# A change to a kernel

A Trainium2 kernel in raw Bass. Each change is traced through the code before it is run; then its result is given, and at the end why.

## The inputs

From the reference program:

~~~python
D_MODEL = 1024
BATCH = 1
SEQ = 512
DEPTH = 2
N_MIXERS = 2
N_RWKV_LAYERS = (DEPTH + N_MIXERS - 1) // N_MIXERS
N_DIFF_LAYERS = DEPTH // N_MIXERS
NORM_EPS = 1e-6
RW_HEAD = 64
RW_HEADS = D_MODEL // RW_HEAD
RW_WIDTH = RW_HEADS * RW_HEAD
RW_N_PROJ = 4
RW_N_MIX = 6
DECAY_LORA = max(32, int(round(1.8 * D_MODEL ** 0.5 / 32)) * 32)
ICLR_LORA = max(32, int(round(1.8 * D_MODEL ** 0.5 / 32)) * 32)
GN_EPS = 64e-5
DA_HEADS = 8
DA_QK_DIM = D_MODEL // DA_HEADS // 2
DA_V_DIM = 2 * DA_QK_DIM
DA_WIDTH = DA_HEADS * DA_V_DIM
DA_SUBLN_EPS = 1e-5
ROPE_THETA = 10000.0
Q_BLOCK = 128
PLE_DIM = 256
N_A_LAYERS = DEPTH // 2
N_B_LAYERS = DEPTH - N_A_LAYERS
CONV_WIDTH = 3
N_HEADS = 8
HEAD_DIM = 64
ATT_WIDTH = N_HEADS * HEAD_DIM
RMS_EPS = 1e-6
_drawn_inputs = setup_inputs
def setup_inputs(seed=0):
    out = dict(first_inputs(seed))
    for name, value in second_inputs(seed + 1).items():
        if name != "x":
            out[name + "_2"] = value
    return out
def setup_inputs(seed=0):
    import zlib
    import numpy as np
    out = dict(_drawn_inputs(seed))
    spreads = {}
    factors = {'rw_w1': 8.0,
     'rw_w2': 8.0,
     'rw_ln_b': 4.214,
     'da_lq1': 5.644,
     'da_lk1': 8.0,
     'da_lq2': 4.533,
     'da_lk2': 7.668,
     'pe_norm': 3.185,
     'norm_kv_2': 8.0,
     'norm_b_2': 7.831,
     'norm_f_2': 2.868}
    for name, (base, spread) in spreads.items():
        noise = np.random.default_rng([zlib.crc32(name.encode()), seed]).standard_normal(out[name].shape)
        drawn = base * np.exp(spread * noise) if base else spread * noise
        out[name] = __import__('jax').numpy.asarray(drawn.astype(out[name].dtype))
    for name, factor in factors.items():
        out[name] = (out[name] * factor).astype(out[name].dtype)
    return out
~~~

## The kernel

This version passes the check below. Parts that the changes do not touch are left out, as marked.

~~~python
import math
from contextlib import ExitStack
import numpy as np
import concourse.bass as bass
from concourse import mybir
P = 128
F32 = mybir.dt.float32
F32R = mybir.dt.float32r
ALU = mybir.AluOpType
ACT = mybir.ActivationFunctionType
AX = mybir.AxisListType
TOK = 512
DM = 1024
NT = DM // P
# ... lines 15 to 18 left out
BL = CH // 2
# ... lines 20 to 41 left out
def constant_tables():
# ... lines 43 to 52 left out
    low_part = np.arange(P) % BL >= BL // 2
    eps = np.tile(np.array([NORM_EPS, GN_EPS, SUB_EPS, 1.0]), (P, 1))
    eps = np.concatenate([eps, np.where(low_part, -1.0, 1.0)[:, None], low_part[:, None]], axis=1)
# ... lines 56 to 81 left out
RUN_K, RUN_R, RUN_V, RUN_GATE = (4, 16), (12, 24), (20, 32), (28, 40)
RUN_RWO, RUN_PE0 = (36, 48), (44, 56)
RUN_DA, RUN_DG = (52, 64), (76, 88)
RUN_DAO, RUN_PE1 = (84, 96), (92, 104)
RUN_CC, RUN_CX, RUN_CB, RUN_CG = (100, 112), (108, 120), (116, 128), (124, 136)
RUN_CO, RUN_SB, RUN_BO = (132, 144), (140, 152), (156, 168)
# ... lines 88 to 98 left out
class Clock:
    def __init__(self, eng, sem):
        self.eng, self.sem, self.n, self.trip = eng, sem, 0, None
    def enter(self, trip, per_trip):
        self.trip, self.per, self.start = trip, per_trip, self.n
    def leave(self, trips):
        assert self.n - self.start == self.per, (self.n - self.start, self.per)
        self.n = self.start + trips * self.per
        self.trip = None
    def step(self, ins):
        ins.then_inc(self.sem, 1)
        self.n += 1
        self.eng.wait_ge(self.sem, self.n if self.trip is None else self.trip * self.per + self.n)
# ... lines 112 to 122 left out
def emit(nc, ctx, a, out):
# ... lines 124 to 140 left out
    WRAW = resident("w_raw", [P, 4, NT, P])
    WHI = resident("w_hi", [P, 2, NT, P], F32R)
    WLO = resident("w_lo", [P, 2, NT, P], F32R)
# ... lines 144 to 185 left out
    XA, UV, SV0, TRI0 = phase([("x_a", [P, NT, 2, CH]), ("uv", [P, NT, 2, CH]), ("sv0", [P, NT, 2, CH]),
                               ("blocks0", [P, 2, NT, CH])], tail_at)
    SVX = (SV0, SV1)
    TURNED = WRAW[:, 2].rearrange("p k n -> p (k n)")
# ... lines 190 to 193 left out
    SP = ACC[:, :].rearrange("p (j t) -> p j t", t=CH)
# ... lines 195 to 222 left out
    def sem(name):
        if name not in made:
            made[name] = ctx.enter_context(nc.semaphore(name))
        return made[name]
# ... lines 227 to 235 left out
        return (KEEP[:, :], MV[:, 5, :], MV[:, 6, :], MV[:, 7, :],
                RKS[:, :].bitcast(F32), KEEP[:, :], TMP[:, 2, :], TMP[:, 3, :])[j]
    D_PLE = dram("d_ple", [2, NT, P, TOK])
    D_BV = dram("d_bonus_v", [NT, P, TOK])
    D_XT = dram("d_x", [NT, P, TOK])
    D_A, D_T = (dram("d_" + n, [NC, NT, 2, CH, CH]) for n in ("a", "t"))
    D_TT = dram("d_turned", [NC, NT, 2, BL, BL])
    def cst(name):
        lo, hi = CONST_COLS[name]
        return CST[:, lo:hi]
    IDENT, ONES = cst("ident"), cst("ones")
    HEADPICK = cst("head_pick").rearrange("p (b m) -> p b m", b=2)
    PICK = cst("pick").rearrange("p (b m) -> p b m", b=2)
    eps_at = CONST_COLS["eps"][0]
    SIGN, IS_LOW = (CST[:, eps_at + n:eps_at + n + 1] for n in (4, 5))
    def eps(n):
        return CST[:, eps_at + n:eps_at + n + 1]
    def prm(g, j=0):
        c = g * NT + j
        return PRM[:, c:c + 1] if isinstance(c, int) else PRM[:, bass.ds(c, 1)]
    block = ctx.enter_context(nc.Block())
    def outs_after(g):
        return 4 * (g + 1) if g < 4 else g + 13 if g < 156 else 168 + 2 * (g - 155)
    @block.sync
    def _(sp):
        def weights(tensor, g0, groups, col0=0, width=P, kt=NT):
            src = tensor.rearrange("(k p) n -> p k n", p=P)
            def four(trip):
                for u in range(4):
                    if g0 >= 4:
                        sp.wait_ge(sem("lo_done"), trip * 4 + (g0 + u - 3))
                    cols = bass.ds((trip * 4 + u) * width + col0, width)
                    dst = WRAW[:, u].rearrange("p k n -> p (k n)").rearrange("p (k n) -> p k n", k=kt)
                    sp.dma_start(dst, src[:, :, cols]).then_inc(sem(f"w_landed{u}"), 16)
            if groups == 1:
                four(0)
            else:
                with sp.Fori(0, groups) as trip:
                    four(trip)
        sp.dma_start(CST[:, 0:FIRST_CONSTS], a["consts"][:, 0:FIRST_CONSTS]).then_inc(sem("x_in0"), 16)
        for t in range(TT):
            sp.dma_start(XROWS[:, t, :], a["x"][0, t * P:(t + 1) * P, :]).then_inc(sem(f"x_in{t}"), 16)
        for layer in range(2):
            sp.dma_start(PROWS[:, layer, :, :], a["p"][layer, 0].rearrange("(t p) d -> p t d", p=P)
                         ).then_inc(sem(f"p_in{layer}"), 16)
            for u in range(2):
                dst = WRAW[:, 2 * layer + u].rearrange("p k n -> p (k n)").rearrange("p (k n) -> p k n", k=2)
                src = a["pe_w_proj"][layer].rearrange("(k p) n -> p k n", p=P)
                sp.dma_start(dst, src[:, :, u * TOK:(u + 1) * TOK]).then_inc(sem(f"w_landed{2 * layer + u}"), 16)
        sp.dma_start(CST[:, FIRST_CONSTS:], a["consts"][:, FIRST_CONSTS:]).then_inc(sem("tables_in"), 16)
        sp.dma_start(KEEP[:, :], a["keep"]).then_inc(sem("tables_in"), 16)
        sp.dma_start(SPREADH[:, :, :], a["spread_heads"]).then_inc(sem("tables_in"), 16)
        win = a["rw_w_in"][0]
        src = win.rearrange("(k p) n -> p k n", p=P)
        def rw_weights(first, last):
            for s in range(first, last):
                g = RUN_K[0] + s
                block_at = (1, 0, 2, 3)[s // NT] * NT + s % NT
                sp.wait_ge(sem("lo_done"), g - 3)
                sp.dma_start(WRAW[:, g % 4], src[:, :, block_at * P:(block_at + 1) * P]).then_inc(sem(f"w_landed{g % 4}"), 16)
        def store_ple(first, last):
            for n in range(first, last):
                if n < PLE_ACT:
                    sp.wait_ge(sem("ple_kept"), n + 1)
                else:
                    sp.wait_ge(sem("bank_free"), n + 1 - PLE_ACT)
                sp.dma_start(D_PLE[n // 8, n % 8], PLEOUT[:, n % 4, :]).then_inc(sem(f"ple_out{n % 4}"), 16)
        rw_weights(0, 2)
        store_ple(0, 4)
        rw_weights(2, 3)
        store_ple(4, 8)
        rw_weights(3, 4)
        store_ple(8, 12)
        sp.wait_ge(sem("xt_done"), len(DVE_TILES))
        sp.wait_ge(sem("xt_kept"), len(ACT_TILES))
        sp.dma_start(D_XT.rearrange("j p t -> p j t"), XT[:, :, :]).then_inc(sem("x_spilled"), 16)
        store_ple(12, 16)
        sp.wait_ge(sem("x_spilled"), 16)
        sp.wait_ge(sem("h_done"), NT)
        for n, name in enumerate(("rw_w1", "rw_a1")):
            sp.dma_start(LW1[:, n], a[name][0].rearrange("(k p) n -> p k n", p=P)).then_inc(sem("lora_in"), 16)
        for n, name in enumerate(("rw_w2", "rw_a2")):
            sp.dma_start(LW2[n * CH:(n + 1) * CH, :], a[name][0]).then_inc(sem("lora_in"), 16)
        rw_weights(4, 2 * NT - 2)
        to_a = D_A.rearrange("(m p) j h s t -> p j h s m t", p=2)
        for j in range(NT):
            rw_weights(2 * NT - 2 + j, 2 * NT - 1 + j)
            sp.wait_ge(sem("a_kept"), j + 1)
            nas = SQ[:, j % 2, :].rearrange("p (h m t) -> p h m t", h=2, t=CH)
            for q in range(2):
                for h in range(2):
                    sp.dma_start(to_a[q, j, h], nas[q * CH:(q + 1) * CH, h]).then_inc(sem(f"a_out{j % 2}"), 16)
        for par in range(2):
            sp.wait_ge(sem(f"a_out{par}"), 16 * 4 * (NT // 2))
        sp.wait_ge(sem("mix_done"), 4 * NT)
        prob = PROB[:, :, :].rearrange("p b e -> p (b e)")[:, 0:CH * CH]
        sp.dma_start(prob, D_A.rearrange("c j h s t -> (c j h) (s t)")).then_inc(sem("prob_in"), 16)
        rw_weights(3 * NT - 2, 4 * NT)
        out_src = a["rw_w_out"][0].rearrange("(k p) n -> p k n", p=P)
        def out_weights(first, last):
            for u in range(first, last):
                sp.wait_ge(sem("lo_done"), RUN_RWO[0] + u - 3)
                sp.dma_start(WRAW[:, u], out_src[:, :, u * P:(u + 1) * P]).then_inc(sem(f"w_landed{u}"), 16)
        out_weights(0, 2)
        solved, turned = D_T.rearrange("c j h s t -> (c j h) (s t)"), D_TT.rearrange("c j h k s -> (c j h) (k s)")
        head = 2 * NT * 2
        def load_blocks(first, last):
            for c in range(first, last):
                for hp in (slice(0, CH), slice(CH, P)):
                    sp.dma_start(blocks_of(hp, c, slice(0, CH)), D_T[c, :, hp.start // CH].rearrange("j s t -> s j t")
                                 ).then_inc(sem(f"blocks_in{c // 4}"), 16)
        def load_turned(pair):
            sp.wait_ge(sem("corner_mm"), 2 * pair - 1)
            for n in range(2):
                for h in range(2):
                    sp.dma_start(TRT[block_rows(h, 0), n], D_TT[2 * pair + n, :, h].rearrange("j k s -> k j s")
                                 ).then_inc(sem("turned_in"), 16)
        sp.wait_ge(sem("inverse_done"), 1)
        sp.dma_start(solved[0:head], prob[0:head]).then_inc(sem("first_out"), 16)
        sp.wait_ge(sem("inverse_done"), 2)
        sp.dma_start(turned[0:head], TURNED[0:head, :]).then_inc(sem("first_out"), 16)
        sp.wait_ge(sem("first_out"), 32)
# ... lines 358 to 368 left out
        sp.wait_ge(sem("v_placed"), 2 * 2 * NC)
        sp.dma_start(XT[:, :, :], D_XT.rearrange("j p t -> p j t")).then_inc(sem("x_spilled"), 16)
        sp.wait_ge(sem("y_even"), 2 * NC)
        sp.wait_ge(sem("y_odd"), 2 * NC)
        sp.dma_start(BVT[:, :, :], D_BV.rearrange("j p t -> p j t")).then_inc(sem("gn_in"), 16)
        sp.dma_start(SPREADH2[:, :, :], a["spread_heads"]).then_inc(sem("gn_in"), 16)
        weights(a["rw_w_out"][0], RUN_RWO[0] + 4, 1, DM // 2)
        weights(a["pe_w_gate"][0], RUN_PE0[0], 1)
        sp.wait_ge(sem("act_ready"), A_RWO + NT)
        sp.dma_start(PP[:, :, :], D_PLE[0].rearrange("j p t -> p j t")).then_inc(sem("pp_in"), 16)
        sp.dma_start(ROPE[:, :, :], a["rope_table"]).then_inc(sem("da_in"), 16)
        sp.dma_start(SPREAD[:, :, :], a["spread_rows"]).then_inc(sem("da_in"), 16)
        for n, name in enumerate(("da_lq1", "da_lk1", "da_lq2", "da_lk2")):
            sp.dma_start(LQ[:, n, :], a[name].to_broadcast([P, CH])).then_inc(sem("da_in"), 16)
        weights(a["pe_w_gate"][0], RUN_PE0[0] + 4, 1, DM // 2)
        win = a["da_w_in"][0]
        src = win.rearrange("(k p) n -> p k n", p=P)
        for i in range(4 * NT):
            block_at = (i % 3) * NT + i // 3 if i < 3 * NT else i
            g = RUN_DA[0] + i
            sp.wait_ge(sem("lo_done"), g - 3)
            sp.dma_start(WRAW[:, g % 4], src[:, :, block_at * P:(block_at + 1) * P]).then_inc(sem(f"w_landed{g % 4}"), 16)
        weights(a["da_w_out"][0], RUN_DAO[0], 2)
        weights(a["pe_w_gate"][1], RUN_PE1[0], 1)
        sp.wait_ge(sem("act_ready"), A_DAO + NT)
        sp.dma_start(PP[:, :, :], D_PLE[1].rearrange("j p t -> p j t")).then_inc(sem("pp_in"), 16)
        weights(a["pe_w_gate"][1], RUN_PE1[0] + 4, 1, DM // 2)
        win = a["w_in_a_2"][0]
        weights(win, RUN_CC[0], 2, 1 * DM)
        weights(win, RUN_CX[0], 2, 2 * DM)
        weights(win, RUN_CB[0], 2, 0)
        weights(win, RUN_CG[0], 2, 3 * DM)
        weights(a["w_out_a_2"][0], RUN_CO[0], 2)
        kv, qg = (w.rearrange("(k p) n -> p k n", p=P) for w in (a["w_kv_2"], a["w_in_b_2"][0]))
        half = HT4 * P
        for i, (kind, pair) in enumerate(SB_SLOTS):
            g = RUN_SB[0] + i
            src, col = {"k": (kv, 0), "v": (kv, half), "q": (qg, 0), "g": (qg, half)}[kind]
            sp.wait_ge(sem("lo_done"), g - 3)
            sp.dma_start(WRAW[:, g % 4], src[:, :, col + pair * P:col + (pair + 1) * P]).then_inc(sem(f"w_landed{g % 4}"), 16)
        weights(a["w_out_b_2"][0], RUN_BO[0], 1, 0, 2 * P, HT4)
        for t in range(TT):
            sp.wait_ge(sem("rows_scaled"), t + 1)
            sp.dma_start(out[0, t * P:(t + 1) * P, 0:TOK], OROWS[:, t, 0:TOK]).then_inc(sem("stored"), 16)
            sp.wait_ge(sem("rows_out"), TT + t + 1)
            sp.dma_start(out[0, t * P:(t + 1) * P, TOK:DM], OROWS[:, t, TOK:DM]).then_inc(sem("stored"), 16)
        sp.wait_ge(sem("stored"), 2 * 16 * TT)
    @block.gpsimd
    def _(pool):
        def low_part(slot, u):
            pool.wait_ge(sem("hi_done"), slot + (u + 1))
            for half in range(2):
                ks = slice(half * HALF, (half + 1) * HALF)
                m = pool.tensor_tensor(WLO[:, u % 2, ks], WRAW[:, u, ks], WHI[:, u % 2, ks].bitcast(F32), ALU.subtract)
            m.then_inc(sem("lo_done"), 1)
        def low_parts(g0, groups):
# ... lines 425 to 431 stand in the diff
        def place_kt(c):
            if c:
                pool.wait_ge(sem("w_mm"), c)
            for h, hp in enumerate((low, up)):
                pool.tensor_copy(XA[hp, :, h, :], KRX[hp, 0, :, chunk(c)]).then_inc(sem("kt_placed"), 1)
                pool.wait_ge(sem("kt_placed"), 2 * c + h + 1)
        def place_v(dst, n):
            for h, hp in enumerate((up, low)):
                pool.tensor_copy(dst(hp, h), VS[hp, n // 2, :, :]).then_inc(sem("v_placed"), 1)
                pool.wait_ge(sem("v_placed"), 2 * n + h + 1)
        def in_sv(c):
            return lambda hp, h: SVX[c % 2][hp, :, h, :]
        def in_uv(hp, h):
            return UV[hp, :, h, :]
        def decay_of(c, width):
            return PC[:, c, :].unsqueeze(2).to_broadcast([P, NT, width])
        def scale_nk(c):
            if c:
                pool.wait_ge(sem("rows_mm"), 2 * c)
            pool.tensor_tensor(NKP, NKX[:, :, :, chunk(c)].rearrange("p n j t -> p j n t"),
                               PC[:, c, :].unsqueeze(2).unsqueeze(3).to_broadcast([P, NT, 2, CH]), ALU.mult
                               ).then_inc(sem("nk_scaled"), 1)
            pool.wait_ge(sem("nk_scaled"), c + 1)
        def scale_state(c):
            pool.wait_ge(sem("state_done"), 2 * c)
            for h, hp in enumerate((low, up)):
                pool.tensor_tensor(SP[hp], SVX[c % 2][hp, :, h, :], decay_of(c, CH)[hp], ALU.mult).then_inc(sem("state_scaled"), 1)
                pool.wait_ge(sem("state_scaled"), 2 * (c - 1) + h + 1)
        for par in range(2):
            pool.wait_ge(sem(f"a_out{par}"), 16 * 4 * (NT // 2))
        scale_nk(0)
        pool.wait_ge(sem("state_zero"), 1)
        place_kt(0)
        pool.wait_ge(sem("v_stacked"), 4 * NT)
        place_v(in_sv(0), 0)
        low_part(RUN_RWO[0], 0)
        scale_nk(1)
        pool.wait_ge(sem("bonus_v"), NT)
        place_v(in_uv, 1)
        for c in range(NC - 1):
            if c:
                scale_state(c)
            place_kt(c + 1)
            if c == 0:
                pool.wait_ge(sem("prob_in"), 48)
            place_v(in_sv(c + 1), 2 * c + 2)
            if c == 0:
                low_part(RUN_RWO[0], 1)
            if c + 3 < NC:
                scale_nk(c + 2)
            pool.wait_ge(sem("yx_mm"), c + 1)
            place_v(in_uv, 2 * c + 3)
        for u in range(2, 4):
            low_part(RUN_RWO[0], u)
        low_parts(RUN_RWO[0] + 4, (SLOTS - RUN_RWO[0]) // 4 - 1)
    @block.tensor
    def _(pe):
        def split_product(dst, g_slot, block_at, k_act, first, last, buf=0):
            hi, lo = block_at(WHI[:, g_slot]), block_at(WLO[:, g_slot])
            a_hi, a_lo = ACTS[buf]
            pe.matmul(dst, hi, a_lo[:, k_act, :], start=first, stop=False)
# ... lines 493 to 526 left out
                if t == TT - 1:
                    m.then_inc(sem("x_turned"), 1)
        pe.wait_ge(sem("prm_in"), 16 * PRM_DMAS)
        pe.transpose(BANK[6][:, 0:P], PRMROWS[:, 0, :], IDENT)
        rest = PARAM_ROWS - P
        pe.transpose(BANK[6][:, P:P + rest], PRMROWS[0:rest, 1, :], IDENT[0:rest, 0:rest]).then_inc(sem("rows_turned"), 1)
        pe.wait_ge(sem("norm_stat"), 2)
        rstd_rows(BANK[7], 0).then_inc(sem("norm_spread"), 1)
        for j, name in ((6, "xt_kept"), (7, "xt_done")):
            pe.wait_ge(sem(name), 1)
            turn_four(BANK[j - 6], [XROWS[:, t, j * P:(j + 1) * P] for t in range(TT)]).then_inc(sem("x_turned"), 1)
        for layer in range(2):
            pe.wait_ge(sem(f"p_in{layer}"), 16)
            for k, (name, n) in enumerate(((("xt_kept", 3), ("xt_done", 3)), (("small_done", 1), ("rstd_kept", 1)))[layer]):
                pe.wait_ge(sem(name), n)
                turn_four(BANK[4 + 2 * layer + k], [PROWS[:, layer, t, k * P:(k + 1) * P] for t in range(TT)]
                          ).then_inc(sem("rows_turned"), 1)
        for g in range(4):
            for m in range(4):
                n = 4 * g + m
                if m == 0:
                    pe.wait_ge(sem("lo_done"), g + 1)
                if n >= 4:
                    pe.wait_ge(sem("ple_kept"), n - 3)
                elif n < 2:
                    pe.wait_ge(sem("xt_kept"), 4 + n)
                else:
                    pe.wait_ge(sem("xt_done"), 2)
                for k in range(2):
                    if n in (0, 8):
                        pe.wait_ge(sem("small_done"), 2 + 2 * (g // 2) + k + 1)
                    def at_block(w, k=k, m=m):
                        return w.rearrange("p k n -> p (k n)")[:, k * TOK + m * P:k * TOK + (m + 1) * P]
                    last = split_product(BANK[m], g % 2, at_block, 4 + 2 * (g // 2) + k, k == 0, k == 1, 1)
                last.then_inc(sem("mm_done"), 1)
        def head_sum(bank, src, j):
            c, b = j % 4, j // 4
            return pe.matmul(bank[c * BL:(c + 1) * BL, :], HEADPICK[:, b, :], src, start=(b == 0), stop=(b == 1),
                             skip_group_check=True, tile_position=(0, c * BL))
        def head_spread(bank, rows, parts, j):
            c, b = j % 4, j // 4
            rows_ = slice(c * BL, (c + 1) * BL)
            return pe.matmul(bank, rows[rows_, b, :], parts[rows_, :], start=True, stop=True, tile_position=(c * BL, 0))
        kept = (("bank_free", 0), ("kk_squared", 0), ("r_kept", NT), ("v_kept", 2 * NT), ("gate_kept", 3 * NT))
        def rw_slot(s, middle=None):
            run, j = divmod(s, NT)
            pe.wait_ge(sem("lo_done"), RUN_K[0] + s + 1)
            name, first = kept[(s - 4) // NT + 1] if s >= 4 else kept[0]
            pe.wait_ge(sem(name), s - 3 - first if s >= 4 else s + 1)
            for k in range(NT):
                if j == 0:
                    pe.wait_ge(sem("act_ready"), A_K + NT * run + k + 1)
                last = split_product(BANK[s % 4], s % 2, lambda w, k=k: w[:, k, :], k, k == 0, k == NT - 1)
                if j == NT - 1 and k < NT - 1:
                    last.then_inc(sem("a_free"), 1)
                if k == 3 and middle is not None:
                    middle()
            last.then_inc(sem("mm_done"), 1)
        low, up = slice(0, CH), slice(CH, P)
        def lora_in(k):
            for n, (mix, rows_) in enumerate(((MIXW, low), (MIXA, up))):
                m = pe.matmul(BANK[6][rows_, :], LW1[:, n, k, :], mix[:, k, :], start=(k == 0), stop=(k == NT - 1),
                              skip_group_check=True)
            m.then_inc(sem("lora_mm"), 1)
        def lora_out(j):
            if j == 0:
                pe.wait_ge(sem("lora_act"), 2)
            else:
# ... lines 595 to 814 left out
        pe.wait_ge(sem("y_odd"), 2 * NC)
        center = cst("center")
        def gn_sums(b):
            pe.wait_ge(sem("gn_squared"), 4 * b + 4)
            for j in range(4 * b, 4 * b + 4):
                m = head_sum(BANK[6], GSQ[:, j, :], j)
            m.then_inc(sem("gn_mm"), 1)
        for j in range(NT):
            if j == NT - 1:
                gn_sums(0)
                pe.wait_ge(sem("gn_kept"), 1)
            pe.matmul(gn_bank(j), center, YT[:, j, :], start=True, stop=True).then_inc(sem("gn_center"), 1)
        gn_sums(1)
        pe.wait_ge(sem("gn_kept"), NT)
        pe.wait_ge(sem("gn_rstd"), 2)
        for j in range(NT):
            if j >= 4:
                pe.wait_ge(sem("gn_scaled"), j - 3)
            head_spread(BANK[4 + j % 4], SPREADHR2, RKC2, j).then_inc(sem("gn_bcast"), 1)
        def whole_slot(run, j, a0, buf, middle=None):
            g, n = run[0] + j, run[1] + j
            pe.wait_ge(sem("lo_done"), g + 1)
            if run == RUN_DAO and j < 3:
                pe.wait_ge(sem("bank_free"), RUN_DAO[1] - (1 if j == 0 else 0))
            else:
                pe.wait_ge(sem("bank_free"), n - 3)
            for k in range(NT):
                if j == 0:
                    pe.wait_ge(sem("act_ready"), a0 + k + 1)
                last = split_product(BANK[j % 4], g % 2, lambda w, k=k: w[:, k, :], k, k == 0, k == NT - 1, buf)
                if k == 2 and middle is not None:
                    middle()
            last.then_inc(sem("mm_done"), 1)
        def run_of(run, a0, buf, tiles=NT, norm=None):
            for j in range(tiles):
                if norm is not None and j == 1:
                    norm[0]()
                whole_slot(run, j, a0, buf, norm[1] if norm is not None and j == 1 else None)
        run_of(RUN_RWO, A_RWO, 0)
        run_of(RUN_PE0, A_PE0, 1, norm=norm_rows(8, 4))
        g0, n0 = RUN_DA
        sums, spread = norm_rows(16, 6)
        def da_dense(first, last):
            for at in range(first, last):
                i, k = divmod(at, NT)
                if at == NT:
                    sums()
                if at == NT + 3:
                    spread()
                if k == 0:
                    pe.wait_ge(sem("lo_done"), g0 + i + 1)
                    pe.wait_ge(sem("bank_free"), n0 + i - (3 if i < 3 else 2))
                if i == 0:
                    pe.wait_ge(sem("act_ready"), A_DA + k + 1)
                m = split_product(BANK[i % 3], i % 2, lambda w, k=k: w[:, k, :], k, k == 0, k == NT - 1)
                if k == NT - 1:
                    m.then_inc(sem("mm_done"), 1)
        def scores(s):
            j, q = divmod(s, TT)
            if s == 0:
                pe.wait_ge(sem("rstd_kept"), 3)
                pe.wait_ge(sem("bank_free"), n0)
            else:
                pe.wait_ge(sem("exp_done"), 2 * s)
            pe.wait_ge(sem("rope_done"), 2 * j + 2)
            w = (q + 1) * P
            for comp in range(2):
                cp = slice(comp * CH, (comp + 1) * CH)
                m = pe.matmul(PS[:, 3 + comp, 0:w], DQT[cp, j, q * P:(q + 1) * P], DKT[cp, j, 0:w], start=True, stop=True)
            m.then_inc(sem("score_mm"), 1)
        def turn_v(j):
# ... lines 886 to 942 left out
        sub_sums(1)
        da_dense(29 * NT, 30 * NT + 4)
        sub_spreads(0)
        da_dense(30 * NT + 4, 31 * NT + 3)
        sub_spreads(1)
        da_dense(31 * NT + 3, 32 * NT)
        run_of(RUN_DAO, A_DAO, 1)
        run_of(RUN_PE1, A_PE1, 0, norm=norm_rows(24, 8))
        run_of(RUN_CC, A_CONV, 1, 4 * NT, norm=norm_rows(32, 11, True))
        run_of(RUN_CO, A_CO, 0)
        g0s, n0s = RUN_SB
        sums, spread = norm_rows(40, 13)
        def sb_dense(first, last):
            for at in range(first, min(last, len(SB_SLOTS) * NT)):
                i, k = divmod(at, NT)
                if at == NT:
                    sums()
                if at == NT + 3:
                    spread()
                if k == 0:
                    pe.wait_ge(sem("lo_done"), g0s + i + 1)
                    if i < 2:
                        pe.wait_ge(sem("bank_free"), n0s + i - 3)
                    elif i > 2:
                        pe.wait_ge(sem("bank_free"), n0s + (i - 2 if i < 5 else i - 1))
                if i < 2:
                    pe.wait_ge(sem("act_ready"), (A_KV, A_QG)[i] + k + 1)
                m = split_product(BANK[sb_bank(i)], (g0s + i) % 2, lambda w, k=k: w[:, k, :], k, k == 0, k == NT - 1,
                                  1 if SB_SLOTS[i][0] in "kv" else 0)
                if k == NT - 1:
                    m.then_inc(sem("mm_done"), 1)
        def logits(s):
            j, q = sb_step(s)
            if s == 0:
                pe.wait_ge(sem("rstd_kept"), 7)
            if s >= 2:
                pe.wait_ge(sem("z_free"), s - 1)
            if s % TT == 0:
                pe.wait_ge(sem("bank_free"), n0s + 3 * j + 2)
            w = (q + 1) * P
            for h in range(2):
# ... lines 984 to 1020 left out
                turn_sv(tick // 4 - 1, max(0, tick - 6))
            sb_dense(at, at + 2)
            if 6 <= tick < SB_STEPS + 6:
                if tick % 4 == 1:
                    pe.wait_ge(sem("sv_turned"), min(HT4, tick // 4))
                turn_weights(tick - 6, 0)
            sb_dense(at + 2, at + 4)
            if 6 <= tick < SB_STEPS + 6:
                turn_weights(tick - 6, 1)
            sb_dense(at + 4, at + 6)
        g0, n0 = RUN_BO
        pe.wait_ge(sem("bank_free"), n0)
        pe.wait_ge(sem("z_free"), SB_STEPS)
        def turn_final(j):
            pe.wait_ge(sem("final_scaled"), j + 1)
            if j >= 4:
                pe.wait_ge(sem("rows_out"), TT)
            for t in range(TT):
                m = pe.transpose(BANK[4 + t][:, (j % 4) * P:(j % 4 + 1) * P], FT[:, j % 4, t * P:(t + 1) * P], IDENT)
            m.then_inc(sem("final_mm"), 1)
        for u in range(4):
            pe.wait_ge(sem("lo_done"), g0 + u + 1)
            for m2 in range(2):
                j = 2 * u + m2
                if j >= 4:
                    pe.wait_ge(sem("bank_free"), n0 + j - 3)
                for k in range(HT4):
                    if j == 0:
                        pe.wait_ge(sem("act_ready"), A_BO + k + 1)
                    def at_block(w, k=k, m2=m2):
                        c = k * 2 * P + m2 * P
                        return w.rearrange("p k n -> p (k n)")[:, c:c + P]
                    last = split_product(BANK[j % 4], u % 2, at_block, k, k == 0, k == HT4 - 1, 1)
                last.then_inc(sem("mm_done"), 1)
                if 2 <= j < 6:
                    turn_final(j - 2)
        for j in range(4, NT - 1):
            turn_final(j)
        pe.wait_ge(sem("acc_done"), 47)
        pe.wait_ge(sem("sq_done"), 48)
        pe.wait_ge(sem("bank_free"), n0 + 5)
        token_sums(BANK[0], [ACC, SQ[:, 1, :]]).then_inc(sem("norm_mm"), 1)
        turn_final(NT - 1)
    @block.scalar
    def _(act):
        def hi(g, trip=0):
            act.wait_ge(sem(f"w_landed{g % 4}"), trip * 16 + 16 * (g // 4 + 1))
            if g >= 2:
                act.wait_ge(sem("mm_done"), trip * 4 + outs_after(g - 2))
            act.activation(WHI[:, g % 2], WRAW[:, g % 4], ACT.Copy).then_inc(sem("hi_done"), 1)
# ... lines 1071 to 1113 left out
        def split_mix(run, k, src):
            n = run * NT + k
            if run:
                if k < NT - 1:
                    act.wait_ge(sem("a_free"), (run - 1) * (NT - 1) + k + 1)
                else:
                    act.wait_ge(sem("mm_done"), RUN_K[1] + run * NT)
# ... lines 1121 to 1139 left out
        for k, (before, slot, outs) in enumerate((((), 0, ()), ((), 0, ()), ((0,), 0, (1,)), ((2, 3), 2, (4,)),
# ... lines 1141 to 1143 left out
            if slot == 2:
# ... lines 1145 to 1153 left out
            if slot > 2:
                hi(slot)
        hi(5)
        def keep_k(j):
            act.wait_ge(sem("mm_done"), RUN_K[1] + j + 1)
# ... lines 1159 to 1168 left out
        for j in range(NT):
# ... lines 1170 to 1191 left out
            hi(RUN_K[0] + j + 2)
# ... lines 1193 to 1224 left out
        for j in range(NT):
            hi(RUN_R[0] + j + 2)
# ... lines 1227 to 1237 left out
        def keep_v(j):
            act.wait_ge(sem("mm_done"), RUN_V[1] + j + 1)
# ... lines 1240 to 1257 left out
        def keep_gate(j):
            act.wait_ge(sem("mm_done"), RUN_GATE[1] + j + 1)
            act.activation(GT[:, j, :], BANK[j % 4], ACT.Silu).then_inc(sem("gate_kept"), 1)
        for j in range(NT):
            hi(RUN_V[0] + j + 2)
# ... lines 1263 to 1278 left out
        for j in range(NT):
            if j < NT - 1:
                hi(RUN_GATE[0] + j + 2)
# ... lines 1282 to 1288 left out
            if j == NT - 1:
                hi(RUN_GATE[0] + j + 2)
# ... lines 1291 to 1295 left out
        act.sem_inc(sem("bank_free"), RUN_RWO[1] - (16 - PLE_ACT))
# ... lines 1297 to 1381 left out
        for j in range(NT):
            if j:
                hi(RUN_RWO[0] + j + 1)
            act.wait_ge(sem("bank_free"), RUN_RWO[1] + j + 1)
# ... lines 1386 to 1400 left out
        g0, n0 = RUN_DA
# ... lines 1402 to 1427 left out
        for tick in range(DA_STEPS + 4):
            p, q = divmod(tick, 4)
            if q == 0 and p:
                hi(g0 + 3 * p + 1)
# ... lines 1432 to 1437 left out
            if q == 1 and p:
                hi(g0 + 3 * p + 2)
            if q == 2:
                hi(g0 + 3 * p + 3)
# ... lines 1442 to 1454 left out
        hi(g0 + 28)
# ... lines 1456 to 1460 left out
        hi(g0 + 29)
# ... lines 1462 to 1464 left out
        hi(g0 + 30)
# ... lines 1466 to 1470 left out
        hi(g0 + 31)
        d_gate(5)
        hi(g0 + 32)
# ... lines 1474 to 1479 left out
        hi(g0 + 33)
# ... lines 1481 to 1512 left out
        g0, n0 = RUN_SB
# ... lines 1514 to 1517 left out
        hi(g0 + 2)
# ... lines 1519 to 1543 left out
        for tick in range(1, SB_TICKS):
# ... lines 1545 to 1548 left out
            if q == 0 and p and 3 * p + 1 < len(SB_SLOTS) + 2:
                hi(g0 + 3 * p + 1)
# ... lines 1551 to 1572 left out
            if q == 1 and 3 * p + 2 > 2:
                hi(g0 + 3 * p + 2)
            if q == 2 and 3 * p + 3 < len(SB_SLOTS) + 2:
                hi(g0 + 3 * p + 3)
# ... lines 1577 to 1605 left out
    def _(dve):
        own = Clock(dve, sem("dve_chain"))
        tt, ts, stt = dve.tensor_tensor, dve.tensor_scalar, dve.scalar_tensor_tensor
        def got(n, trip=0):
            dve.wait_ge(sem("mm_done"), trip * 4 + (n + 1))
# ... lines 1611 to 1635 left out
        def lo_mix(run, k, src):
            dve.wait_ge(sem("hi_act"), A_K + run * NT + k + 1)
            tt(ALO[:, k, :], src, AHI[:, k, :].bitcast(F32), ALU.subtract).then_inc(sem("act_ready"), 1)
# ... lines 1639 to 1645 left out
        def lo_p(t):
            dve.wait_ge(sem("p_hi"), t + 1)
            tt(ALO2[:, 4 + t, :], BANK[4 + t], AHI2[:, 4 + t, :].bitcast(F32), ALU.subtract).then_inc(sem("small_done"), 1)
# ... lines 1649 to 1671 left out
        for j in range(NT):
            own.step(tt(DX[:, j, :], H[:, j, 0:TOK], H[:, j, 1:TOK + 1], ALU.subtract))
# ... lines 1674 to 1708 left out
            tt(chunks(K_)[:, :, 1:CH], chunks(T1)[:, :, 1:CH], chunks(E)[:, :, 0:CH - 1], ALU.mult)
            own.step(dve.tensor_copy(chunks(K_)[:, :, 0:1], chunks(T1)[:, :, 0:1]))
            dve.wait_ge(sem("k_factor"), j + 1)
            own.step(stt(out=T1, in0=T1, scalar=-1.0, in1=A_, op0=ALU.mult, op1=ALU.mult))
            tt(A_, T1, PI, ALU.mult)
            tt(KH_, KH_, T3, ALU.mult).then_inc(sem("el_done"), 1)
        def receptance(j):
            got(RUN_R[1] + j)
            dve.wait_ge(sem("decays"), 2 * j + 2)
            tt(KRX[:, 1, j, :], BANK[j % 4], TMP[:, j % 2, :], ALU.mult).then_inc(sem("r_kept"), 1)
        def bonus_mul(j):
            dve.wait_ge(sem("r_kept"), j + 1)
            dve.wait_ge(sem("el_done"), j + 1)
            stt(out=bonus_product(j), in0=KRX[:, 1, j, :], scalar=prm(R_K, j), in1=NKX[:, 1, j, :], op0=ALU.mult, op1=ALU.mult
                ).then_inc(sem("bonus_mul"), 1)
        def mix_v(j):
            mixed(MV[:, j, :], MU_V, j).then_inc(sem("mix_done"), 1)
# ... lines 1726 to 1731 stand in the diff
            if j == 5:
                dve.wait_ge(sem("bonus_mm"), 1)
# ... lines 1734 to 1747 stand in the diff
        for j in range(4):
            mix_gate(j)
        dve.wait_ge(sem("bonus_kept"), 1)
        stt(out=RKC[:, :], in0=BANK[7], scalar=IS_LOW, in1=RKS[:, :].bitcast(F32), op0=ALU.mult, op1=ALU.add
            ).then_inc(sem("bonus_kept"), 1)
        for j in range(4, NT):
            mix_gate(j)
        def bonus(j):
            dve.wait_ge(sem("v_kept"), j + 1)
            dve.wait_ge(sem("bonus_bcast"), j + 1)
            if j >= 2:
                dve.wait_ge(sem(f"bv_out{j % 2}"), 16 * (j // 2))
            tt(TMP[:, 2 + j % 2, :], TMP[:, j % 2, :], BANK[5 + 2 * (j % 2)], ALU.mult).then_inc(sem("bonus_v"), 1)
        for j in range(2):
            bonus(j)
        dve.wait_ge(sem("prob_in"), 16)
        blk = PROB[:, :, 0:BL * CH].rearrange("p b (s t) -> p b s t", t=CH)
# ... lines 1765 to 1774 left out
                bonus(n // 3 + 1)
            if n == 12:
                for k in range(NT - 1):
                    lo_mix(3, k, H[:, k, 1:TOK + 1])
                bonus(5)
                lo_mix(3, NT - 1, H[:, NT - 1, 1:TOK + 1])
            if n in (17, 22):
                bonus(n // 5 + 3)
        flat = PROB[:, :, :].rearrange("p b e -> p (b e)")
        for w in (BL, 16, 8, 4, 2, 1):
            row_step = 2 * w * (CH + 1)
            corners = [flat[:, i * row_step + (w + s) * CH:i * row_step + (w + s) * CH + w] for i in range(1) for s in range(1)]
            below = bass.AP(corners[0].tensor, corners[0].offset, [corners[0].ap[0], [row_step, CH // (2 * w)], [CH, w], [1, w]])
            dve.memset(below, 0.0)
        diagonal = flat[:, 0:CH * CH:CH + 1]
        dve.memset(diagonal, 1.0).then_inc(sem("inverse_done"), 1)
        for par in range(2):
            dve.wait_ge(sem(f"bv_out{par}"), 16 * (NT // 2))
        dve.wait_ge(sem("v_turn_mm"), NT)
        dve.wait_ge(sem("bonus_bcast"), NT)
        dve.wait_ge(sem("inverse_done"), 1)
        dve.wait_ge(sem("lo_done"), RUN_GATE[0] + NT - 1)
        dve.tensor_copy(TURNED[:, :].rearrange("p (k s) -> p k s", s=BL), blk[:, 0].rearrange("p s t -> p t s")[:, 0:BL, :]
                        ).then_inc(sem("inverse_done"), 1)
        dve.memset(SV0[:, :], 0.0).then_inc(sem("state_zero"), 1)
        low, up = slice(0, CH), slice(CH, P)
        incl = cst("incl_s").unsqueeze(1).to_broadcast([P, 4, CH])
        strict = cst("strict_s").unsqueeze(1).to_broadcast([P, 4, CH])
        def products_of(c, g, h):
            return BANK[h + (6 if 2 * c + g == 1 else 0)].rearrange("p (j n t) -> p j n t", n=2, t=CH)
        def keep_strict(c, g):
            dve.wait_ge(sem("x_mm"), 2 * c + g + 1)
            for h, other in enumerate((up, low)):
                tt(XA[other, 4 * g:4 * g + 4, h, :], products_of(c, g, h)[other, :, 0, :], strict[other], ALU.mult
                   ).then_inc(sem("x_kept"), 1)
        def keep_incl(c, g):
            for h in range(2):
                tt(XR[:, c % 2, 4 * g:4 * g + 4, h, :], products_of(c, g, h)[:, :, 1, :], incl, ALU.mult).then_inc(sem("x_kept"), 1)
        def tiles(x):
            return x.rearrange("p (j t) -> p j t", t=CH)
        def next_state(c):
            dve.wait_ge(sem("s_mm"), c + 1)
            for h, hp in enumerate((low, up)):
                dst = SVX[(c + 1) % 2][hp, :, h, :]
                if c == 0:
# ... lines 1820 to 1868 left out
        def split_lo(a0, buf, k, src, scale=None):
            dve.wait_ge(sem("hi_act"), a0 + k + 1)
            a_hi, a_lo = ACTS[buf]
            if scale is None:
                m = tt(a_lo[:, k, :], src, a_hi[:, k, :].bitcast(F32), ALU.subtract)
            else:
                m = stt(out=a_lo[:, k, :], in0=src, scalar=scale, in1=a_hi[:, k, :].bitcast(F32),
                        op0=ALU.mult, op1=ALU.subtract)
# ... lines 1877 to 1880 left out
        def sum_square(n, first):
            dve.wait_ge(sem("sq_done"), n + 1)
            if first:
# ... lines 1884 to 1924 left out
        for j in range(NT):
            residual_tile(RUN_RWO, j)
# ... lines 1927 to 1946 left out
        own.step(tt(LAM[:, 4:5], LAM[:, 3:4], LAM[:, 2:3], ALU.subtract))
# ... lines 1948 to 2044 left out
        tt(RK8L[:, :], RK8[:, :], RK8H[:, :].bitcast(F32), ALU.subtract).then_inc(sem("sub_rstd"), 1)
# ... lines 2046 to 2153 left out
        def suffix_sums(s):
# ... lines 2155 to 2169 left out
            tt(suf, z, suf, ALU.subtract).then_inc(sem("z_free"), 1)
# ... lines 2171 to 2240 left out
~~~

## The check

Each version is built for the chip and then run in the instruction-level simulator with its race detector on. The run must end, and the outputs must be finite and agree with the reference within bounds. A version can fail by a data race, a semaphore race, a deadlock, NaN or inf, wrong values, a read of memory that it has not written, or a refusal by the build. The simulator fills memory that was never written with NaN and refuses most reads of bytes that still belong to an earlier tile. The race detector takes semaphore waits and drains, with what follows from them, as order. Queue order serves between TensorE's matmuls and transposes, except in the row-tile case below; on another engine it does not order a compute instruction's write after an earlier compute instruction's read, whatever the distance. It also counts as data races, when nothing orders them, two engines on one PSUM bank and 32-partition quadrant, reads included; two matmuls from different row tiles of one tiling mode into one bank and quadrant; and two Pool instructions in which different Q7 cores both read or both write the same 16 partitions, the cores being counted from each operand's start partition. A wait on an engine's compute instruction covers its earlier compute instructions. Most reads of SBUF or PSUM bytes last written under another tensor's name are refused, padding included.

## Change 1, to the kernel above

~~~diff
--- before.py
+++ after.py
@@ -425,7 +425,12 @@
             with pool.Fori(0, groups) as i:
                 for u in range(4):
                     low_part(i * 4 + g0, u)
-        low_parts(0, RUN_GATE[0] // 4)
+        low_parts(0, RUN_R[0] // 4)
+        low_part(RUN_R[0], 0)
+        low_part(RUN_R[0], 1)
+        low_part(RUN_V[0], 2)
+        low_part(RUN_V[0], 3)
+        low_parts(RUN_V[0] + 4, 1)
         for n in range(NT):
             low_part(RUN_GATE[0] + n - n % 4, n % 4)
         low, up = slice(0, CH), slice(CH, P)
@@ -1726,6 +1731,10 @@
         def mix_gate(j):
             own.step(mixed(H[:, j, 1:TOK + 1], MU_G, j))
             dve.sem_inc(sem("mix_done"), 1)
+        def weight_low(slot):
+            u = slot % 4
+            dve.wait_ge(sem("hi_done"), slot + 1)
+            tt(WLO[:, u % 2], WRAW[:, u], WHI[:, u % 2].bitcast(F32), ALU.subtract).then_inc(sem("lo_done"), 1)
         dve.wait_ge(sem("z_mm"), NT)
         for j in range(NT - 2):
             elements(j)
@@ -1734,14 +1743,17 @@
             mix_v(j)
             receptance(j)
             bonus_mul(j)
+            weight_low(RUN_R[0] + j + 2)
         mix_v(6)
         mix_v(7)
         receptance(6)
+        weight_low(RUN_V[0])
         elements(6)
         for k in range(NT - 1):
             lo_mix(2, k, MV[:, k, :])
         receptance(7)
         lo_mix(2, NT - 1, MV[:, NT - 1, :])
+        weight_low(RUN_V[0] + 1)
         elements(7)
         bonus_mul(6)
         bonus_mul(7)
~~~

### Trace

1. The diff, in order.
   - Pool hunk: `low_parts(0, RUN_GATE[0] // 4)` becomes `low_parts(0, RUN_R[0] // 4)`. After it come `low_part(RUN_R[0], 0)`, `low_part(RUN_R[0], 1)`, `low_part(RUN_V[0], 2)`, `low_part(RUN_V[0], 3)` and `low_parts(RUN_V[0] + 4, 1)`. These touch WRAW, WHI, WLO, `hi_done` and `lo_done`.
   - First DVE hunk: defines `weight_low(slot)` with the same buffers and semaphores.
   - Second DVE hunk: calls it six times in the j loop, then for `RUN_V[0]` and `RUN_V[0] + 1`.

2. Slot cover. The old Pool code did 28 // 4 = 7 groups, slots 0 to 27. The new code does 12 // 4 = 3 groups, slots 0 to 11, then 12, 13, 22, 23, and 24 to 27. The DVE calls cover 12 + j + 2 for j = 0..5, which is 14 to 19, then 20 and 21. Every slot from 0 to 27 is done once, and the gate loop still does 28 to 35. The total of `lo_done` is unchanged, so later absolute counts stay right.

3. Indices and operands of `weight_low`. For slot 14, u = 2: WRAW[:, 2], WHI[:, 0], WLO[:, 0], wait `hi_done` >= 15. For slot 21, u = 1: WRAW[:, 1], WHI[:, 1], WLO[:, 1], wait `hi_done` >= 22. Pool's `low_part` uses the same parity and the same count `slot + u + 1` (20 + 2 + 1 = 23 for slot 22). The operands are SBUF, all 128 partitions, both inputs starting at partition 0, so the DVE form is legal. The bytes of WRAW are covered through `hi`, which waits on `w_landed` before incrementing `hi_done`.

4. Could DVE overwrite WLO while the PE still reads the earlier slot? For slot 14, `hi(14)` waits `mm_done` >= `outs_after(12)` = 25, the end of slot 12's matmuls, which read WLO[:, 0]. DVE then waits `hi_done` >= 15. The old reader is finished, and the same holds for 15 to 21.

5. Could the new DVE waits close a cycle? In trip j, `receptance(j)` waits `mm_done` >= 25 + j, the product of slot 12 + j. `weight_low(14 + j)` then needs `hi(14 + j)`, which waits for that same product. The PE's slot 14 + j waits `lo_done` >= 15 + j, given in trip j, and trip j + 2 is the first to need that product in `receptance`. For `weight_low(20)`, `hi(20)` needs slot 18, whose low part came in trip 4. For `weight_low(21)`, `hi(21)` needs slot 19, already needed by `receptance(7)`. The printed waits show no cycle. The rest of ScalarE's loop bodies is left out.

6. `lo_done` now has two incrementing engines. The readers are counting waits: in `rw_slot`, `pe.wait_ge(sem("lo_done"), RUN_K[0] + s + 1)`, and in SP, `sp.wait_ge(sem("lo_done"), g - 3)`. Each count must identify the particular slots finished. Is Pool's increment for slot 13 ordered before DVE's for slot 14?
   - Pool's slot 13 waits `hi_done` >= 14, then subtracts WRAW[:, 1] and WHI[:, 1] into WLO[:, 1] in two halves.
   - DVE's slot 14 waits `hi_done` >= 15. `hi(14)` waits `mm_done` >= 25, the product of slot 12. Slot 12 on the PE waited `lo_done` >= 13, which Pool's slots 0 to 12 give.
   - Nothing in this chain waits for `lo_done` >= 14. `receptance(0)` waits for the same `mm_done` >= 25. `bonus_mul(0)` waits on `r_kept` and `el_done`, neither tied to slot 13 in the printed lines.
   - With the count at 13 the next increment may thus be Pool's for 13 or DVE's for 14. The PE at slot 13 waits for 14 and either satisfies it. If DVE's comes first, the PE reads WLO[:, 1] while Pool is writing it.

7. Within the DVE run the order is sound: slots 14 to 21 are incremented in turn by one strict FIFO engine, whose in-order queue the Trainium skill states. In the old code all were on Pool, so the handover question did not arise.

8. The return handover, slot 21 on DVE and slot 22 on Pool. Pool waits `hi_done` >= 23. `hi(22)` waits `mm_done` >= `outs_after(20)` = 33, the product of slot 20. That product needs `lo_done` >= 21 and `act_ready` through `lo_mix(2, 7)`. DVE issues `weight_low(RUN_V[0] + 1)` only after `lo_mix(2, NT - 1, ...)`, so completion of the mix does not imply completion of slot 21's subtraction. The increment for 22 can arrive at count 21 before that for slot 21, and the PE's wait for 22 at slot 21 can be met by either. This is a second case of the same fault.

9. Does another wait restore the order? SP's load of slot 17 waits `lo_done` >= 14 and overwrites WRAW[:, 1], so it is another consumer of the ambiguous count and no guard. Pool has no wait on DVE before slot 22 except through `hi_done`. ScalarE's `hi(14)` does not wait on `lo_done`. Some ScalarE lines between the printed calls are left out, but no printed line makes DVE's slot 14 depend on Pool's slot 13.

10. Weighing. The arithmetic, coverage, buffer parity and reuse of WLO close. What stays open is the pair of handovers on `lo_done`: 13 against 14 and 21 against 22. Typical timing may give right values, since Pool starts slot 13 well before slot 12's product ends, but a detector that takes only waits and drains, with what follows from them, as order sees two unordered increments either of which can meet `lo_done` >= 14. The resulting unordered access to WLO is a consequence of that ambiguous wait. The forecast is a semaphore race, first at the handover from Pool to DVE.

Verdict before the run: it fails with a semaphore race (chance of passing: 7 in 100).

### Result

The version failed with a semaphore race.

~~~text
SemaphoreRace: DVE (I-10393) increments semaphore 111:lo_done from 14 to 15 and is not ordered after SP (I-223)'s wait for it >= 14, which can be met by Pool (I-871) (incremented it to 14) and also by this update: on hardware the wait may pass after either.
~~~

## Trying a fix

Step 6 found it: Pool's increment to 14 belongs to slot 13, DVE's from 14 to 15 to slot 14, and SP's wait for 14 guards the load of slot 17. Each handover needs a wait on `lo_done`, step 8's slot 21 to 22 included.

~~~diff
--- before.py
+++ after.py
@@ -429,4 +429,5 @@
         low_part(RUN_R[0], 0)
         low_part(RUN_R[0], 1)
+        pool.wait_ge(sem("lo_done"), RUN_V[0] + 2)
         low_part(RUN_V[0], 2)
         low_part(RUN_V[0], 3)
@@ -1734,4 +1735,5 @@
         def weight_low(slot):
             u = slot % 4
+            dve.wait_ge(sem("lo_done"), slot)
             dve.wait_ge(sem("hi_done"), slot + 1)
             tt(WLO[:, u % 2], WRAW[:, u], WHI[:, u % 2].bitcast(F32), ALU.subtract).then_inc(sem("lo_done"), 1)
~~~

DVE's slot 14 now follows the 14 Pool increments, and Pool's slot 22 follows all 22, so every counting wait names fixed slots. The added waits need only slot 13's and slot 21's low parts, which do not depend on the waiting work, so no printed cycle arises. No count changes. What remains is a hidden cycle or race in `elements` or ScalarE's left-out lines. Chance of passing: 88 in 100.

The patched version passed the check.

The run confirms that the two waits together pass the check; it was not run on a chip. The patch cures the fault, because at each handover the new engine's increment now follows the increments that the earlier waits count. Slots 14 to 21 stay on DVE. It gives up some overlap, slot 14 with slot 13 and slot 22 with slot 21. The forecast's "need only slot 13's and slot 21's low parts" is too narrow: for slots 15 to 21 the wait asks for DVE's own previous increment. No run tested the Pool wait alone.

## Why change 1 failed

For a wait for at least a count, an increment that the wait did not count is safe when it is ordered after the wait, or after the increments that the wait counted. In the change, DVE's increment for slot 14 was ordered neither after SP's wait for 14 nor after Pool's increment for slot 13, which that wait should count. In the old code Pool incremented for both slots of each handover, so the count named the slot.

A chip could be harmed. If DVE were first, SP could load slot 17 into WRAW[:, 1] while Pool still reads it for slot 13, and the PE could read WLO[:, 1] too early. Not run.

The trace in hindsight. The forecast was right. Step 6 decided it. It named the PE's wait for 14; the message names SP's wait for the same value, which step 9 placed at the load of slot 17. The result settles that the left-out ScalarE lines, mentioned in step 9, do not supply the missing order at the first handover.

The second handover of step 8 recounts correctly: `hi(22)` needs count 33 of `mm_done`, slot 20's product, not slot 21's low part. The message does not reach it. The patched version orders it with Pool's wait for `lo_done` >= 22. Step 10's "Pool starts slot 13 well before slot 12's product ends" is a guess about timing.

To carry over. When part of a counted sequence moves from one engine to another but keeps the semaphore, check at each handover whether the new engine's increment is ordered after the old engine's last one or after every wait for the value that this last one reaches, on SP as well as on the consuming engine.
